# A change to a kernel

A Trainium2 kernel in Tile. Each change is traced through the code before it is run; then its result is given, and at the end why.

## The inputs

From the reference program:

~~~python
D_MODEL = 1024
BATCH = 1
SEQ = 1024
DEPTH = 1
HEAD_DIM = 64
DIL_GROUPS = ((128, 1), (512, 4), (2048, 16))
N_DIL_GROUPS = 3
A_HEADS_PER_GROUP = 4
A_HEADS = N_DIL_GROUPS * A_HEADS_PER_GROUP
A_WIDTH = A_HEADS * HEAD_DIM
A_OUT = A_HEADS_PER_GROUP * HEAD_DIM
SB_HEADS = 8
SB_WIDTH = SB_HEADS * HEAD_DIM
BLOCK = 128
ROPE_THETA = 10000.0
MEM_LEN = 256
X_HEADS = 4
X_HEAD_DIM = 128
X_WIDTH = X_HEADS * X_HEAD_DIM
D_FF = ((8 * D_MODEL // 3 + 127) // 128) * 128
CONV_WIDTH = 3
EPS = 1e-6
IN_COLS = 3 * A_WIDTH + 3 * SB_WIDTH + 2 * D_MODEL
kernel_name = "hybrid_dilated_stickbreak_gated_block"
_drawn_inputs = setup_inputs
def setup_inputs(seed: int = 0) -> dict:
    key = jax.random.key(seed)
    ks = jax.random.split(key, 20)
    f32 = jnp.float32
    def w(k, shape, fan_in):
        return jax.random.normal(k, shape, f32) * (fan_in ** -0.5)
    def gain(k, shape):
        return 1.0 + 0.02 * jax.random.normal(k, shape, f32)
    L = DEPTH
    return {
        "x": jax.random.normal(ks[0], (BATCH, SEQ, D_MODEL), f32),
        "mem": jax.random.normal(ks[1], (BATCH, MEM_LEN, D_MODEL), f32),
        "ln_mix_g": gain(ks[2], (L, D_MODEL)),
        "w_in": w(ks[3], (L, D_MODEL, IN_COLS), D_MODEL),
        "b_gate": 0.02 * jax.random.normal(ks[4], (L, 2 * D_MODEL), f32),
        "w_branch_a": w(ks[5], (L, A_OUT, D_MODEL), A_OUT),
        "w_branch_b": w(ks[6], (L, SB_WIDTH, D_MODEL), SB_WIDTH),
        "w_out": w(ks[7], (L, D_MODEL, D_MODEL), D_MODEL),
        "ln_x_g": gain(ks[8], (L, D_MODEL)),
        "ln_mem_g": gain(ks[9], (L, D_MODEL)),
        "w_xq": w(ks[10], (L, D_MODEL, X_WIDTH), D_MODEL),
        "w_xkv": w(ks[11], (L, D_MODEL, 2 * X_WIDTH), D_MODEL),
        "w_xo": w(ks[12], (L, X_WIDTH, D_MODEL), X_WIDTH),
        "ln_ffn_g": gain(ks[13], (L, D_MODEL)),
        "w_up": w(ks[14], (L, D_MODEL, 2 * D_FF), D_MODEL),
        "conv_w": w(ks[15], (L, CONV_WIDTH, 2 * D_FF), CONV_WIDTH),
        "conv_b": 0.02 * jax.random.normal(ks[16], (L, 2 * D_FF), f32),
        "w_down": w(ks[17], (L, D_FF, D_MODEL), D_FF),
        "ln_f_g": gain(ks[18], (D_MODEL,)),
    }
def setup_inputs(seed=0):
    import zlib
    import numpy as np
    out = dict(_drawn_inputs(seed))
    spreads = {}
    factors = {'ln_mix_g': 5.767,
     'b_gate': 8.0,
     'ln_x_g': 8.0,
     'ln_mem_g': 8.0,
     'ln_ffn_g': 3.783,
     'conv_b': 3.973,
     'ln_f_g': 2.902}
    for name, (base, spread) in spreads.items():
        noise = np.random.default_rng([zlib.crc32(name.encode()), seed]).standard_normal(out[name].shape)
        drawn = base * np.exp(spread * noise) if base else spread * noise
        out[name] = __import__('jax').numpy.asarray(drawn.astype(out[name].dtype))
    for name, factor in factors.items():
        out[name] = (out[name] * factor).astype(out[name].dtype)
    return out
~~~

## The kernel

This version passes the check below. Parts that the changes do not touch are left out, as marked.

~~~python
from contextlib import ExitStack
import concourse.bass as bass
import concourse.tile as tile
from concourse import mybir
from concourse._compat import with_exitstack
F32 = mybir.dt.float32
F32R = mybir.dt.float32r
AF = mybir.ActivationFunctionType
ALU = mybir.AluOpType
PSUM = bass.MemoryType.PSUM
DRAM = bass.MemoryType.DRAM
P = 128
T = 1024
D = 1024
NK = D // P
HT = 512
MEM = 256
EPS = 1e-6
NEG = -1.0e30
DIL = (1, 4, 16)
NA = 6
NS = 4
# ... lines 23 to 47 stand in the diff
        raw = bp.tile([P, n], F32, tag="wr", name="wr", bufs=3)
        nc.sync.dma_start(raw, dram)
        return raw
    def split(raw):
        n = raw.shape[1]
        hi = bp.tile([P, n], F32R, tag="wh", name="wh", bufs=4)
        lo = bp.tile([P, n], F32R, tag="wl", name="wl", bufs=4)
# ... lines 55 to 62 stand in the diff
        hi = bp.tile([P, NK, HT], F32R, tag="a2h", name="a2h", bufs=2)
        lo = bp.tile([P, NK, HT], F32R, tag="a2l", name="a2l", bufs=2)
        return hi, lo
    def mm3(ps, wl, rl, first, last):
        (wh, wo), (rh, ro) = wl, rl
        nc.tensor.matmul(ps, wh, rh, start=first, stop=False)
        nc.tensor.matmul(ps, wh, ro, start=False, stop=False)
        nc.tensor.matmul(ps, wo, rh, start=False, stop=last)
    def hilo(hi, lo, ps, scale=None):
        if scale is None:
            nc.scalar.activation(hi, ps, AF.Copy)
            nc.vector.tensor_tensor(lo, ps, f(hi), op=ALU.subtract)
# ... lines 75 to 87 stand in the diff
            tp = pp.tile([P, 512], F32, tag="tr", name="trg", bufs=2)
            for i, xn in enumerate(xns):
# ... lines 90 to 100 stand in the diff
    cst = ap.tile([P, 512], F32, name="cst")
# ... lines 102 to 149 stand in the diff
            for h in range(2):
                for kk in range(4):
# ... lines 152 to 165 stand in the diff
            if dil == 1:
                nc.scalar.activation(xs[:, h * HT:(h + 1) * HT], ps[h], AF.Copy)
            else:
                nc.scalar.activation(xs.rearrange("p (r l) -> p r l", r=dil)[:, :, h * n:(h + 1) * n],
# ... lines 170 to 177 stand in the diff
        nc.vector.tensor_tensor(qb[0:64], src[64:128], f(qb[64:128]), op=ALU.subtract)
        return qa, qb
# ... lines 180 to 187 stand in the diff
            nc.gpsimd.dma_start(kh[b], kh[a])
# ... lines 189 to 201 stand in the diff
        if g not in tab:
            c = ap.tile([P, T], F32, tag="cos", name="cos")
# ... lines 204 to 209 stand in the diff
        for b in range(4):
            o = (b ^ 1) * 32
            nc.gpsimd.dma_start(xw[b * 32:(b + 1) * 32], xs[o:o + 32])
        nc.vector.tensor_tensor(xs, xs, c, op=ALU.mult)
        nc.gpsimd.tensor_tensor(xw, xw, s, op=ALU.mult)
        nc.vector.tensor_tensor(xs, xs, xw, op=ALU.add)
        return xs
    pairs = {}
    def proj_pair(p):
        st = pairs[p] = {}
        dil = DIL[p // 2] if p < NA else 1
        jq, jk, jv = (p, 6 + p, 12 + p) if p < NA else (18 + p - NA, 22 + p - NA, 26 + p - NA)
        def do_q():
            xs = evac_perm(jq, dil)
            if p < NA:
# ... lines 225 to 236 stand in the diff
        st = pairs[p]
        if g == 2:
            win, c0, n, mask, blocks = (i // 2) * 256, (i % 2) * P, P, bdiag, [i]
        else:
            nb = 8 if g == 0 else 2
            if i % nb == 0:
                win, c0, n, mask, blocks = i * P, 0, P, band[:, 128:256], [i]
            else:
                win, c0, n, mask, blocks = (i - 1) * P, 0, 256, band, [i - 1, i]
        nb = len(blocks)
        ps = pp.tile([P, 512], F32, tag="zz", name="zs", bufs=2)
        sp = ap.tile([P, 2, 256], F32, tag="kg", name="sp", bufs=4)
        ost = ap.tile([P, OW], F32, tag="ost", name="ost", bufs=3)
        nm = ap.tile([P, 2], F32, tag="nm", name="nm", bufs=3)
        for a in range(2):
            q, (kh, kl) = st["q"][a], st["k"][a]
            z = ps[:, a * 256:(a + 1) * 256]
            ql = q[:, i * P:(i + 1) * P]
            nc.tensor.matmul(z, ql, kh[:, win:win + 256], start=True, stop=False)
            nc.tensor.matmul(z, ql, kl[:, win:win + 256], start=False, stop=True)
        for a in range(2):
            nc.vector.tensor_tensor_reduce(sp[:, a, :n], ps[:, a * 256 + c0:a * 256 + c0 + n], mask, 1.0, NEG * 2,
                                           ALU.add, ALU.max, ost[:, 128 + a:129 + a])
        nc.vector.tensor_scalar(nm, ost[:, 128:130], -0.125, None, op0=ALU.mult)
        for a in range(2):
            nc.scalar.activation(sp[:, a, :n], sp[:, a, :n], AF.Exp, scale=0.125, bias=nm[:, a:a + 1],
                                 accum_out=ost[:, 130 + a:131 + a])
        tp = pp.tile([P, 512], F32, tag="tr", name="trp", bufs=2)
        for a in range(2):
            for b in range(nb):
                o = (a * nb + b) * P
                nc.tensor.transpose(tp[:, o:o + P], sp[:, a, b * P:(b + 1) * P], ident)
# ... lines 269 to 280 stand in the diff
        elif g == 1:
            r, b = i // 2, i % 2
            nc.gpsimd.dma_start(o_d.rearrange("(l r) c -> r l c", r=4)[r, b * P:(b + 1) * P, cols], ost)
        else:
            for e in range(2):
                nc.gpsimd.dma_start(o_d.rearrange("(l r) c -> r l c", r=16)[2 * i + e, :, cols],
                                    ost[e * 64:(e + 1) * 64])
    def combine(t4):
        tps = [pp.tile([P, 512], F32, tag="tr", name="trc", bufs=2) for _ in range(2)]
        for q in range(4):
            t = t4 * 4 + q
            c = ap.tile([P, 3, 2, OW], F32, tag="kg", name="cmb", bufs=4)
            nc.gpsimd.dma_start(c.rearrange("p a b c -> p (a b c)"), o_d[t * P:(t + 1) * P, :])
            m = c[:, :, :, 128:130]
            l = c[:, :, :, 130:132]
            w = ap.tile([P, 8, 2, 2], F32, tag="cw", name="cw", bufs=2)
            mx = w[:, 3]
            nc.vector.tensor_tensor(mx, m[:, 0], m[:, 1], op=ALU.max)
            nc.vector.tensor_tensor(mx, mx, m[:, 2], op=ALU.max)
            e = w[:, 0:3]
            for g in range(3):
                nc.vector.tensor_tensor(e[:, g], m[:, g], mx, op=ALU.subtract)
            nc.scalar.activation(e.rearrange("p a b c -> p (a b c)"), e.rearrange("p a b c -> p (a b c)"), AF.Exp,
                                 scale=0.125)
            el = w[:, 4:7]
            for g in range(3):
                nc.vector.tensor_tensor(el[:, g], e[:, g], l[:, g], op=ALU.mult)
            nc.vector.tensor_tensor(el[:, 0], el[:, 0], el[:, 1], op=ALU.add)
            nc.vector.tensor_tensor(el[:, 0], el[:, 0], el[:, 2], op=ALU.add)
            nc.vector.reciprocal(w[:, 7], el[:, 0])
            y = ap.tile([P, 2, 2, 64], F32, tag="ost", name="ycmb", bufs=3)
            ys = ap.tile([P, 2, 2, 64], F32, tag="at", name="yscr", bufs=4)
            for g in range(3):
                nc.vector.tensor_tensor(e[:, g], e[:, g], w[:, 7], op=ALU.mult)
                dst = y if g == 0 else ys
                for b in range(2):
                    nc.vector.tensor_tensor(dst[:, b], c[:, g, b, 0:128].rearrange("p (h d) -> p h d", h=2),
                                            e[:, g, b].unsqueeze(2).to_broadcast([P, 2, 64]), op=ALU.mult)
                if g:
                    nc.vector.tensor_tensor(y, y, ys, op=ALU.add)
            for b in range(2):
                nc.tensor.transpose(tps[b][:, q * P:(q + 1) * P], y[:, b].rearrange("p h d -> p (h d)"), ident)
        for b in range(2):
            ye = ap.tile([P, 512], F32, tag="at", name="ye", bufs=4)
            nc.scalar.activation(ye, tps[b], AF.Copy)
            nc.gpsimd.dma_start(yt_d[b, :, t4 * HT:(t4 + 1) * HT], ye)
    av_cur = {}
    def sb_unit(p, i):
        st = pairs[p]
        L = P * (i + 1)
        if i % 4 == 0:
            av_cur[p] = pp.tile([P, 512], F32, tag="av", name="avs", bufs=1)
        av = av_cur[p]
        pieces = [(0, L)] if L <= 512 else ([(0, 384), (384, 640)] if L == 640 else [(0, 512), (512, L)])
        ats = []
        for a in range(2):
            q, (kh, kl) = st["q"][a], st["k"][a]
            ql = q[:, i * P:(i + 1) * P]
            kp = ap.tile([P, T], F32, tag="kg", name="kp", bufs=4)
            gg = ap.tile([P, T], F32, tag="kg", name="gg", bufs=4)
            for c0, c1 in pieces:
                z = pp.tile([P, 512], F32, tag="zz", name="zz", bufs=2)
                n = max(c1 - c0, 256)
                nc.tensor.matmul(z[:, :n], ql, kh[:, c0:c0 + n], start=True, stop=False)
                nc.tensor.matmul(z[:, :n], ql, kl[:, c0:c0 + n], start=False, stop=True)
# ... lines 346 to 353 stand in the diff
            at = []
            for b0 in range(0, i + 1, 4):
                nb = min(4, i + 1 - b0)
                tp = pp.tile([P, 512], F32, tag="tr", name="tra", bufs=2)
                for b in range(nb):
                    nc.tensor.transpose(tp[:, b * P:(b + 1) * P], gg[:, (b0 + b) * P:(b0 + b + 1) * P], ident)
                s = ap.tile([P, 512], F32, tag="at", name="at", bufs=4)
                nc.scalar.activation(s[:, :nb * P], tp[:, :nb * P], AF.Copy)
                at.append(s)
            ats.append(at)
        for b in range(i + 1):
            for a in range(2):
                nc.tensor.matmul(av[a * 64:(a + 1) * 64, (i % 4) * P:(i % 4 + 1) * P],
                                 st["v"][:, b, a * 64:(a + 1) * 64], ats[a][b // 4][:, (b % 4) * P:(b % 4 + 1) * P],
                                 start=b == 0, stop=b == i)
        if i % 4 == 3:
            ye = ap.tile([P, 512], F32, tag="at", name="ye", bufs=4)
            nc.vector.tensor_copy(ye, av)
            nc.gpsimd.dma_start(yt_d[2 + p - NA, :, (i // 4) * HT:(i // 4 + 1) * HT], ye)
# ... lines 373 to 375 left out
    for p in range(NA + NS):
# ... lines 377 to 381 left out
        for _ in range(ng):
            gemms.append((gate, (gates.pop(0),)))
# ... lines 384 to 388 left out
            while k < ngm and k * nu <= u * ngm:
                gemms[k][0](*gemms[k][1])
                k += 1
            fn(*a)
        while k < len(gemms):
            gemms[k][0](*gemms[k][1])
            k += 1
    def quad(name):
        return [pp.tile([P, HT], F32, tag="mm", name=name, bufs=3) for _ in range(3)] + [
            pp.tile([P, HT], F32, tag="av", name=name, bufs=1)]
    def tok_gemm(th, ch, nkg, wdram, lhs, done):
        ps = quad("mmt")
        for kg in range(nkg):
            ws = list(wchunks(wdram[ch, kg]))
            lh = [lhs(2 * kg + kk) for kk in range(2)]
            for t in range(4):
                ts_ = slice(t * P, (t + 1) * P)
                for kk in range(2):
                    lhi, llo = lh[kk]
# ... lines 408 to 430 stand in the diff
    merged = [act2(), act2()]
    for m in range(NK):
        gs = []
# ... lines 434 to 440 stand in the diff
            ws += [(wh[:, c:c + P], wl[:, c:c + P]) for c in range(0, wh.shape[1], P)]
        for th in range(2):
            hs = slice(th * HT, (th + 1) * HT)
            pa = pp.tile([P, HT], F32, tag="mm", name="pa", bufs=3)
            pbr = pp.tile([P, HT], F32, tag="mm", name="pbr", bufs=3)
            for j in range(6):
                yh, yl = yT[j]
                mm3(pa if j < 2 else pbr, ws[j], (yh[:, hs], yl[:, hs]), j in (0, 2), j in (1, 5))
            ga, gb = gs[0][:, hs], gs[1][:, hs]
            nc.vector.tensor_tensor(ga, pa, ga, op=ALU.mult)
            nc.vector.tensor_tensor(gb, pbr, gb, op=ALU.mult)
            nc.vector.tensor_tensor(ga, ga, gb, op=ALU.add)
            hilo(merged[th][0][:, m], merged[th][1][:, m], ga)
    sa.close()
    hpool = ctx.enter_context(tc.tile_pool(name="hpool", bufs=1))
    h = []
    for t in range(8):
# ... lines 458 to 466 stand in the diff
            tok_gemm(th, ch, 4, w_out, lambda k: (hi[:, k], lo[:, k]), residual)
    def feat_gemm(ps, dram, n2):
        for k0, wh, wl in wchunks(dram):
# ... lines 470 to 512 stand in the diff
            for mt in range(2):
                vs = slice(hd * P, (hd + 1) * P)
                mm3(av, (VM[0][:, mt, vs], VM[1][:, mt, vs]), pl[mt], mt == 0, mt == 1)
            o.append(pair_tile("o"))
            hilo(*o[hd], av)
        for hp in range(2):
            for t in range(4):
                soft(hp, t)
            for e in range(2):
                read(hp, e)
        return o
# ... lines 524 to 556 stand in the diff
                    nc.gpsimd.tensor_copy(u[:, 0:2], carry[:, j])
                nc.scalar.activation(u[:, 2:], ps, AF.Copy)
                cw = V_CW + 3 * j
                nc.scalar.activation(y, ps, AF.Identity, scale=vec[:, cw + 2:cw + 3], bias=vec[:, V_CB + j:V_CB + j + 1])
                if th == 0:
                    nc.gpsimd.tensor_copy(carry[:, j], u[:, HT:HT + 2])
                nc.vector.scalar_tensor_tensor(y, u[:, 1:HT + 1], vec[:, cw + 1:cw + 2], y, op0=ALU.mult, op1=ALU.add)
# ... lines 564 to 591 stand in the diff
    inv = (1.0 / (np.float32(10000.0) ** (np.arange(half, dtype=np.float32) * np.float32(2.0 / 64)))).astype(np.float32)
    ang = np.arange(T, dtype=np.float32)[:, None] * inv[None, :]
    cos, sin = np.cos(ang).astype(np.float32), np.sin(ang).astype(np.float32)
    c = np.concatenate([cos, cos, cos, cos], 1).T
    s = np.concatenate([-sin, sin, -sin, sin], 1).T
    tabs = np.stack([np.stack([a.reshape(P, T // d, d).transpose(0, 2, 1).reshape(P, T) for a in (c, s)]) for d in DIL])
    a = np.arange(P)[:, None]
    k = np.arange(256)[None, :]
    dist = a - k + P
    band = np.where((dist >= 0) & (dist <= P), 0.0, NEG)
    k = np.arange(P)[None, :]
    bd = np.where((a >= k) & (a // 64 == k // 64), 0.0, NEG)
    st = np.where(k < a, 0.0, NEG)
    consts = np.concatenate([np.eye(P), band, bd, st], 1).astype(np.float32)
    return np.ascontiguousarray(tabs.astype(np.float32)), np.ascontiguousarray(consts)
def _lay_out(i):
    import numpy as np
    a = {k: np.asarray(v) for k, v in i.items()}
    c = np.ascontiguousarray
    def feat(w, nk=None):
        k, n = w.shape
        return c(w.reshape(k // P, P, n // P, P).transpose(2, 1, 0, 3).reshape(n // P, P, k))
    def tok(w):
        k, n = w.shape
        return c(w.reshape(k // 256, 2, P, n // HT, HT).transpose(3, 0, 2, 1, 4).reshape(n // HT, k // 256, P, 1024))
    def col(v):
        return v.reshape(-1, P).T
    w_in = feat(a["w_in"][0])
    w_br = c(np.concatenate([feat(a["w_branch_a"][0]), feat(a["w_branch_b"][0])], 2))
    cw = a["conv_w"][0].reshape(3, 2 * NF, P).transpose(2, 1, 0).reshape(P, -1)
    vecs = c(np.concatenate([col(a["ln_mix_g"][0]), col(a["ln_x_g"][0]), col(a["ln_mem_g"][0]), col(a["ln_ffn_g"][0]),
                             col(a["b_gate"][0]), col(a["conv_b"][0]), cw], 1))
# ... lines 624 to 630 stand in the diff
    }
def _program(arrays):
    import concourse.bacc as _bacc
    import concourse.tile as _tile
    from concourse import mybir as _mybir
    nc = _bacc.Bacc("TRN2", target_bir_lowering=False, num_devices=1)
    args = [nc.dram_tensor(f"in_{n}_dram", a.shape, _mybir.dt.from_np(a.dtype), kind="ExternalInput").ap()
            for n, a in arrays.items()]
    args.append(nc.dram_tensor("out_0_dram", (T, D), F32, kind="ExternalOutput").ap())
    with _tile.TileContext(nc, schedule_with_timeline_sim=True) as tc:
        hybrid_layer(tc, *args)
    return nc
def kernel(**inputs):
    from concourse.bass_utils import run_bass_kernel_spmd as _run
    arrays = _lay_out(inputs)
    nc = _program(arrays)
    r = _run(nc, [{f"in_{n}_dram": a for n, a in arrays.items()}], core_ids=[0])
    return r.results[0]["out_0_dram"].reshape(1, T, D)
~~~

## The check

Each version is built for the chip and then run in the instruction-level simulator with its race detector on. The run must end, and the outputs must be finite and agree with the reference within bounds. A version can fail by a data race, a semaphore race, a deadlock, NaN or inf, wrong values, a read of memory that it has not written, or a refusal by the build. The simulator fills memory that was never written with NaN and refuses most reads of bytes that still belong to an earlier tile. Tile gives a tile its slot at its first write; tiles of one tag take their slots in the order in which the code first writes them, while other ready work may be reordered; a deadlock over slots is found when the kernel is built.

## Change 1, to the kernel above

~~~diff
--- before.py
+++ after.py
@@ -23,25 +23,25 @@
 DFF = 2816
 NF = DFF // P
 OW = 132
+NST = 11
 GATES = (0, 0, 0, 0, 0, 0, 1, 1, 1)
 TAIL_MIX = 4
 V_MIX, V_X, V_MEM, V_FFN, V_BG, V_CB, V_CW, V_N = 0, 8, 16, 24, 32, 48, 92, 224
 @with_exitstack
-def hybrid_layer(ctx: ExitStack, tc: tile.TileContext, x, mem, w_in, w_br, w_out, w_xq, w_xk, w_xv, w_xo, w_up,
+def hybrid_layer(ctx: ExitStack, tc: tile.TileContext, x, xT, mem, memT, w_in, w_br, w_out, w_xq, w_xk, w_xv, w_xo, w_up,
                  w_down, vecs, ln_f, consts, tabs, out):
     nc = tc.nc
     cp = ctx.enter_context(tc.tile_pool(name="cp", bufs=1))
     dp = ctx.enter_context(tc.tile_pool(name="dp", bufs=1, space=DRAM))
     bp = ctx.enter_context(tc.tile_pool(name="bp", bufs=1))
     pp = ctx.enter_context(tc.tile_pool(name="pp", bufs=1, space=PSUM))
-    skv = ExitStack()
-    kvp = skv.enter_context(tc.tile_pool(name="kvp", bufs=1, side="right"))
     ident = cp.tile([P, P], F32, name="ident")
     vec = cp.tile([P, V_N], F32, name="vec")
-    neghalf = cp.tile([P, 1], F32, name="neghalf")
+    neghalf = cp.tile([P, 8], F32, name="neghalf")
     ga_d = dp.tile([16, P, T], F32, name="ga_d")
     yt_d = dp.tile([6, P, T], F32, name="yt_d")
     o_d = dp.tile([T, NA * OW], F32, name="o_d")
+    rs_d = dp.tile([T], F32, name="rs_d")
     def f(ap):
         return ap.bitcast(F32)
     def raw_w(dram, n=1024):
@@ -55,8 +55,8 @@
         nc.scalar.activation(hi, raw, AF.Copy)
         nc.vector.tensor_tensor(lo, raw, f(hi), op=ALU.subtract)
         return hi, lo
-    def wchunks(dram, n=1024):
-        raw = raw_w(dram, n)
+    def wchunks(dram, n=1024, raw=None):
+        raw = raw_w(dram, n) if raw is None else raw
         for c in range(0, n, 512):
             yield (c // P, ) + split(raw[:, c:min(n, c + 512)])
     def act2():
@@ -75,13 +75,8 @@
         else:
             nc.scalar.activation(hi, ps, AF.Copy, scale=scale)
             nc.vector.scalar_tensor_tensor(lo, ps, scale, f(hi), op0=ALU.mult, op1=ALU.subtract)
-    def rstd_of(xt, junk):
-        ss = bp.tile([P, 1], F32, tag="ss", name="ss", bufs=4)
-        nc.scalar.activation(junk, xt, AF.Square, accum_out=ss)
-        nc.vector.tensor_scalar(ss, ss, 1.0 / D, EPS, op0=ALU.mult, op1=ALU.add)
-        rs = bp.tile([P, 1], F32, tag="rs", name="rs", bufs=4)
-        nc.gpsimd.tensor_tensor(rs, ss, neghalf, op=ALU.pow)
-        return rs
+    def rstd(ss, n=1):
+        nc.gpsimd.tensor_tensor(ss, ss, neghalf[:, :n], op=ALU.pow)
     def transpose_gain(xns, dst, gain):
         n = len(xns)
         for k in range(NK):
@@ -90,11 +85,11 @@
                 nc.tensor.transpose(tp[:, i * P:(i + 1) * P], xn[:, k * P:(k + 1) * P], ident)
             hi, lo = dst(k)
             hilo(hi, lo, tp[:, :n * P], vec[:, gain + k:gain + k + 1])
-    def normed(xt, junk, dst=None):
-        rs = rstd_of(xt, junk)
-        dst = xt if dst is None else dst
-        nc.vector.tensor_scalar(dst, xt, rs, None, op0=ALU.mult)
-        return dst
+    def row_bcast(cols, n):
+        tp = pp.tile([P, 512], F32, tag="tr", name="trr", bufs=2)
+        for i in range(n):
+            nc.tensor.transpose(tp[:, i * P:(i + 1) * P], cols[:, i:i + 1].to_broadcast([P, P]), ident)
+        return tp
     sa = ExitStack()
     ap = sa.enter_context(tc.tile_pool(name="ap", bufs=1, side="right"))
     nc.vector.memset(neghalf, -0.5)
@@ -102,48 +97,41 @@
     band = cst[:, 0:256]
     bdiag = cst[:, 256:384]
     strict = cst[:, 384:512]
-    KT = (kvp.tile([P, 4, MEM], F32R, name="kth"), kvp.tile([P, 4, MEM], F32R, name="ktl"))
-    VM = (kvp.tile([P, 2, HT], F32R, name="vmh"), kvp.tile([P, 2, HT], F32R, name="vml"))
     nT = [act2(), act2()]
-    def junk():
-        return ap.tile([P, D], F32, tag="kg", name="junk", bufs=4)
-    mts = []
-    for t in range(2):
-        mt = ap.tile([P, D], F32, tag="kg", name="mt", bufs=4)
-        nc.sync.dma_start(mt, mem[t * P:(t + 1) * P, :])
-        mts.append(mt)
+    J0 = (0, 6, 12)
+    nc.sync.dma_start(vec, vecs)
+    raw0 = [raw_w(w_in[J0[0]])]
+    ws0 = []
+    for k in range(NK):
+        xt = ap.tile([P, T], F32, tag="xs", name="xt", bufs=4)
+        nc.sync.dma_start(xt, xT[k])
+        if k < 2:
+            raw0.append(raw_w(w_in[J0[k + 1]]))
+        for h in range(2):
+            hilo(nT[h][0][:, k], nT[h][1][:, k], xt[:, h * HT:(h + 1) * HT], vec[:, V_MIX + k:V_MIX + k + 1])
     nc.sync.dma_start(ident, consts[:, 0:P])
-    nc.sync.dma_start(vec, vecs)
-    xts = []
+    nc.sync.dma_start(cst, consts[:, P:])
+    rs8 = ap.tile([P, 8], F32, name="rs8")
     for t in range(8):
-        xt = ap.tile([P, D], F32, tag="st", name="xt", bufs=9)
-        nc.sync.dma_start(xt, x[t * P:(t + 1) * P, :])
-        xts.append(xt)
-    nc.sync.dma_start(cst, consts[:, P:])
-    mT = [ap.tile([P, 4, MEM], F32R, tag="xs", name="mT", bufs=4) for _ in range(4)]
-    transpose_gain([normed(mt, junk()) for mt in mts], lambda k: (mT[k // 4][:, k % 4], mT[2 + k // 4][:, k % 4]), V_MEM)
-    def mem_k():
-        for j in range(4):
-            ps = pp.tile([P, MEM], F32, tag="mm", name="pk", bufs=3)
-            for k0, wh, wl in wchunks(w_xk[j]):
-                for kk in range(4):
-                    k, ks = k0 + kk, slice(kk * P, (kk + 1) * P)
-                    mm3(ps, (wh[:, ks], wl[:, ks]), (mT[k // 4][:, k % 4], mT[2 + k // 4][:, k % 4]), k == 0, k == NK - 1)
-            hilo(KT[0][:, j], KT[1][:, j], ps)
-    def mem_v():
-        ps = [pp.tile([P, HT], F32, tag="mm", name="pv", bufs=3) for _ in range(2)]
-        for kg in range(4):
-            for k0, wh, wl in wchunks(w_xv[kg]):
-                k = 2 * kg + k0 // 4
-                for t in range(2):
-                    ts_ = slice(t * P, (t + 1) * P)
-                    mm3(ps[t], (mT[k // 4][:, k % 4, ts_], mT[2 + k // 4][:, k % 4, ts_]), (wh, wl), k == 0, k == NK - 1)
-        for t in range(2):
-            hilo(VM[0][:, t], VM[1][:, t], ps[t])
-    for th in range(2):
-        xns = [normed(xt, junk()) for xt in xts[4 * th:4 * th + 4]]
-        transpose_gain(xns, lambda k: (nT[th][0][:, k], nT[th][1][:, k]), V_MIX)
-        (mem_v if th else mem_k)()
+        xk = ap.tile([P, D], F32, tag="kg", name="xk", bufs=4)
+        nc.sync.dma_start(xk, x[t * P:(t + 1) * P, :])
+        nc.scalar.activation(xk, xk, AF.Square, accum_out=rs8[:, t:t + 1])
+    nc.vector.tensor_scalar(rs8, rs8, 1.0 / D, EPS, op0=ALU.mult, op1=ALU.add)
+    rstd(rs8, 8)
+    rbc = ap.tile([P, T], F32, name="rbc")
+    for q in range(2):
+        nc.vector.tensor_copy(rbc[:, q * HT:(q + 1) * HT], row_bcast(rs8[:, 4 * q:4 * q + 4], 4))
+    zsc = ap.tile([P, 2, 8], F32, name="zsc")
+    nc.vector.tensor_scalar(zsc[:, 0], rs8, 0.125, None, op0=ALU.mult)
+    nc.vector.tensor_scalar(zsc[:, 1], rs8, -0.125, None, op0=ALU.mult)
+    nc.gpsimd.dma_start(rs_d.rearrange("(t p) -> p t", p=P), rs8)
+    rs_p1 = ap.tile([P, 8], F32, name="rs_p1")
+    rs_p2 = ap.tile([P, 8], F32, name="rs_p2")
+    for r in range(4):
+        nc.gpsimd.dma_start(rs_p1[:, 2 * r:2 * r + 2], rs_d.rearrange("(c p r) -> r p c", c=2, r=4)[r])
+    for e in range(2):
+        nc.gpsimd.dma_start(rs_p2[e * 64:(e + 1) * 64], rs_d.rearrange("(l b e) -> e l b", b=8, e=2)[e])
+    rs_perm = {1: rs8, 4: rs_p1, 16: rs_p2}
     def project(j):
         ps = [pp.tile([P, HT], F32, tag="mm", name="mm", bufs=3) for _ in range(2)]
         for k0, wh, wl in wchunks(w_in[j]):
@@ -152,14 +140,32 @@
                     k, ks = k0 + kk, slice(kk * P, (kk + 1) * P)
                     mm3(ps[h], (wh[:, ks], wl[:, ks]), (nT[h][0][:, k], nT[h][1][:, k]), k == 0, k == NK - 1)
         return ps
+    def project_first():
+        bank = lambda tag, bufs: pp.tile([P, HT], F32, tag=tag, name="mm0", bufs=bufs)
+        ps = [[bank("mm", 3), bank("mm", 3)], [bank("mm", 3), bank("av", 1)], [bank("zz", 2), bank("zz", 2)]]
+        for c in range(2):
+            ws = [split(raw0[j][:, c * 512:(c + 1) * 512]) for j in range(3)]
+            for kk in range(4):
+                k, ks = 4 * c + kk, slice(kk * P, (kk + 1) * P)
+                for j in range(3):
+                    for h in range(2):
+                        mm3(ps[j][h], (ws[j][0][:, ks], ws[j][1][:, ks]), (nT[h][0][:, k], nT[h][1][:, k]), k == 0,
+                            k == NK - 1)
+        return dict(zip(J0, ps))
+    ready = project_first()
+    def projected(j):
+        return ready.pop(j) if j in ready else project(j)
+    def evac_rstd(j):
+        ps = projected(j)
+        xs = ap.tile([P, T], F32, tag="xs", name="xr", bufs=4)
+        for h in range(2):
+            hs = slice(h * HT, (h + 1) * HT)
+            nc.vector.tensor_tensor(xs[:, hs], ps[h], rbc[:, hs], op=ALU.mult)
+        return xs
     def gate(j):
-        ps = project(30 + j)
-        g = ap.tile([P, T], F32, tag="xs", name="gpre", bufs=4)
-        for h in range(2):
-            nc.scalar.activation(g[:, h * HT:(h + 1) * HT], ps[h], AF.Identity, bias=vec[:, V_BG + j:V_BG + j + 1])
-        nc.gpsimd.dma_start(ga_d[j], g)
+        nc.gpsimd.dma_start(ga_d[j], evac_rstd(30 + j))
     def evac_perm(j, dil):
-        ps = project(j)
+        ps = projected(j)
         xs = ap.tile([P, T], F32, tag="xs", name="xs", bufs=4)
         n = HT // dil
         for h in range(2):
@@ -170,8 +176,8 @@
                                      ps[h].rearrange("p (l r) -> p r l", r=dil), AF.Copy)
         return xs
     def q_stacks(src):
-        qa = ap.tile([P, T], F32R, tag="st", name="qa", bufs=9)
-        qb = ap.tile([P, T], F32R, tag="st", name="qb", bufs=9)
+        qa = ap.tile([P, T], F32R, tag="st", name="qa", bufs=NST)
+        qb = ap.tile([P, T], F32R, tag="st", name="qb", bufs=NST)
         nc.scalar.activation(qa[0:64], src[0:64], AF.Copy)
         nc.scalar.activation(qb[64:128], src[64:128], AF.Copy)
         nc.vector.tensor_tensor(qa[64:128], src[0:64], f(qa[0:64]), op=ALU.subtract)
@@ -180,8 +186,8 @@
     def k_stacks(src):
         res = []
         for lo, hi in ((0, 64), (64, 128)):
-            kh = ap.tile([P, T], F32R, tag="st", name="kh", bufs=9)
-            kl = ap.tile([P, T], F32R, tag="st", name="kl", bufs=9)
+            kh = ap.tile([P, T], F32R, tag="st", name="kh", bufs=NST)
+            kl = ap.tile([P, T], F32R, tag="st", name="kl", bufs=NST)
             a, b = slice(lo, hi), slice(64 - lo, 128 - lo)
             nc.scalar.activation(kh[a], src[a], AF.Copy)
             nc.vector.tensor_tensor(kl[a], src[a], f(kh[a]), op=ALU.subtract)
@@ -189,13 +195,14 @@
             nc.gpsimd.dma_start(kl[b], kl[a])
             res.append((kh, kl))
         return res
-    def v_tokens(xs):
+    def v_tokens(xs, rs):
         v = ap.tile([P, 8, P], F32, tag="v", name="v", bufs=2)
         for q in range(2):
             tp = pp.tile([P, 512], F32, tag="tr", name="trv", bufs=2)
             for i in range(4):
                 nc.tensor.transpose(tp[:, i * P:(i + 1) * P], xs[:, (4 * q + i) * P:(4 * q + i + 1) * P], ident)
-            nc.vector.tensor_copy(v[:, 4 * q:4 * q + 4, :].rearrange("p a b -> p (a b)"), tp)
+            nc.vector.tensor_tensor(v[:, 4 * q:4 * q + 4, :], tp.rearrange("p (a b) -> p a b", a=4),
+                                    rs[:, 4 * q:4 * q + 4].unsqueeze(2).to_broadcast([P, 4, P]), op=ALU.mult)
         return v
     tab = {}
     def rope(xs, g):
@@ -204,6 +211,10 @@
             s = ap.tile([P, T], F32, tag="sin", name="sin")
             nc.sync.dma_start(c, tabs[g, 0])
             nc.sync.dma_start(s, tabs[g, 1])
+            rp = rbc.rearrange("p (l r) -> p r l", r=DIL[g])
+            for tb in (c, s):
+                tv = tb.rearrange("p (r l) -> p r l", r=DIL[g])
+                nc.vector.tensor_tensor(tv, tv, rp, op=ALU.mult)
             tab[g] = (c, s)
         c, s = tab[g]
         xw = ap.tile([P, T], F32, tag="xs", name="xw", bufs=4)
@@ -225,12 +236,14 @@
                 rope(xs, p // 2)
             st["q"] = q_stacks(xs)
         def do_k():
-            xs = evac_perm(jk, dil)
             if p < NA:
+                xs = evac_perm(jk, dil)
                 rope(xs, p // 2)
+            else:
+                xs = evac_rstd(jk)
             st["k"] = k_stacks(xs)
         def do_v():
-            st["v"] = v_tokens(evac_perm(jv, dil))
+            st["v"] = v_tokens(evac_perm(jv, dil), rs_perm[dil])
         return [do_q, do_k, do_v]
     def dil_unit(p, i):
         g = p // 2
@@ -269,12 +282,15 @@
         pt = ap.tile([P, 512], F32, tag="at", name="pt", bufs=4)
         nc.scalar.activation(pt[:, :2 * nb * P], tp[:, :2 * nb * P], AF.Copy)
         av = pp.tile([P, 512], F32, tag="av", name="avd", bufs=1)
-        for a in range(2):
-            for b in range(nb):
+        for b in range(nb):
+            for a in range(2):
                 o = (a * nb + b) * P
-                nc.tensor.matmul(av[:, a * 64:(a + 1) * 64], pt[:, o:o + P], st["v"][:, blocks[b], a * 64:(a + 1) * 64],
+                nc.tensor.matmul(av[a * 64:(a + 1) * 64, 0:P], st["v"][:, blocks[b], a * 64:(a + 1) * 64], pt[:, o:o + P],
                                  start=b == 0, stop=b == nb - 1)
-        nc.vector.tensor_copy(ost[:, 0:128], av[:, 0:128])
+        ot = ap.tile([P, P], F32, tag="ot", name="ot", bufs=2)
+        nc.scalar.activation(ot, av[:, 0:P], AF.Copy)
+        nc.tensor.transpose(av[:, P:2 * P], ot, ident)
+        nc.vector.tensor_copy(ost[:, 0:128], av[:, P:2 * P])
         cols = slice(p * OW, (p + 1) * OW)
         if g == 0:
             nc.gpsimd.dma_start(o_d[i * P:(i + 1) * P, cols], ost)
@@ -346,8 +362,8 @@
                 n = c1 - c0
                 if c1 == L:
                     nc.vector.tensor_tensor(z[:, n - P:n], z[:, n - P:n], strict, op=ALU.add)
-                nc.scalar.activation(kp[:, c0:c1], z[:, :n], AF.Sigmoid, scale=-0.125)
-                nc.scalar.activation(gg[:, c0:c1], z[:, :n], AF.Sigmoid, scale=0.125)
+                nc.scalar.activation(kp[:, c0:c1], z[:, :n], AF.Sigmoid, scale=zsc[:, 1, i:i + 1])
+                nc.scalar.activation(gg[:, c0:c1], z[:, :n], AF.Sigmoid, scale=zsc[:, 0, i:i + 1])
             rev = kp[:, L - 1::-1] if L == T else kp[:, 0:L][:, ::-1]
             nc.vector.tensor_tensor_scan(rev, rev, rev, 1.0, op0=ALU.mult, op1=ALU.bypass)
             nc.vector.tensor_tensor(gg[:, 0:L - 1], gg[:, 0:L - 1], kp[:, 1:L], op=ALU.mult)
@@ -408,23 +424,37 @@
                     mm3(ps[t], (lhi[:, ts_], llo[:, ts_]), ws[kk][1:], kg == 0 and kk == 0, kg == nkg - 1 and kk == 1)
         for t in range(4):
             done(4 * th + t, ch, ps[t])
+    ssq = {}
     def residual(t, ch, ps):
         hs = h[t][:, ch * HT:(ch + 1) * HT]
         nc.vector.tensor_tensor(hs, ps, hs, op=ALU.add)
-    def norm_T(th, gain, pool):
+        if ch == 0:
+            ssq[t] = bp.tile([P, 2], F32, tag="ss", name="ss", bufs=16)
+        ss = ssq[t]
+        nc.scalar.activation(ps, hs, AF.Square, accum_out=ss[:, ch:ch + 1])
+        nc.vector.tensor_scalar(ss[:, ch:ch + 1], ss[:, ch:ch + 1], 1.0 / D, ss[:, 0:1] if ch else EPS, op0=ALU.mult,
+                                op1=ALU.add)
+        if ch:
+            rstd(ss[:, 1:2])
+    def norm_T(th, gain, scaled):
         hi, lo = act2()
         xns = []
         for t in range(4 * th, 4 * th + 4):
-            xn = pool.tile([P, D], F32, tag="xb", name="xn", bufs=8)
-            xns.append(normed(h[t], xn, xn))
+            rs = ssq[t][:, 1:2]
+            if scaled:
+                xn = xp.tile([P, D], F32, tag="xb", name="xn", bufs=NXB)
+                nc.vector.tensor_scalar(xn, h[t], rs, None, op0=ALU.mult)
+                xns.append(xn)
+            else:
+                xns.append(h[t])
+                nc.vector.tensor_scalar(rs, rs, XS, None, op0=ALU.mult)
         transpose_gain(xns, lambda k: (hi[:, k], lo[:, k]), gain)
         return hi, lo
     yT = []
     for j in range(6):
         raw = raw_w(yt_d[j])
-        tag, nb = ("st", 9) if j < 4 else ("xs", 4)
-        hi = ap.tile([P, T], F32R, tag=tag, name="yh", bufs=nb)
-        lo = ap.tile([P, T], F32R, tag=tag, name="yl", bufs=nb)
+        hi = ap.tile([P, T], F32R, tag="st", name="yh", bufs=NST)
+        lo = ap.tile([P, T], F32R, tag="st", name="yl", bufs=NST)
         nc.scalar.activation(hi, raw, AF.Copy)
         nc.vector.tensor_tensor(lo, raw, f(hi), op=ALU.subtract)
         yT.append((hi, lo))
@@ -434,7 +464,7 @@
         for j in (m, 8 + m):
             g = ap.tile([P, T], F32, tag="kg", name="g", bufs=4)
             nc.sync.dma_start(g, ga_d[j])
-            nc.scalar.activation(g, g, AF.Sigmoid)
+            nc.scalar.activation(g, g, AF.Sigmoid, bias=vec[:, V_BG + j:V_BG + j + 1])
             gs.append(g)
         ws = []
         for _, wh, wl in wchunks(w_br[m], 768):
@@ -458,9 +488,54 @@
         ht = hpool.tile([P, D], F32, name=f"h{t}")
         nc.gpsimd.dma_start(ht, x[t * P:(t + 1) * P, :])
         h.append(ht)
-    sx = ExitStack()
-    xp = sx.enter_context(tc.tile_pool(name="xp", bufs=1, side="right"))
+    xp = ctx.enter_context(tc.tile_pool(name="xp", bufs=1, side="right"))
     XS = P ** -0.5
+    NXB = 14
+    NEARLY = 2
+    carry = xp.tile([P, 2 * NF, 2], F32, name="carry")
+    gF = xp.tile([P, D], F32, name="gF")
+    nc.gpsimd.dma_start(gF, bass.AP(tensor=ln_f.tensor, offset=ln_f.offset, ap=[[0, P], [1, D]]))
+    def slot(shape, dt, name):
+        return xp.tile(shape, dt, tag="xb", name=name, bufs=NXB)
+    KV = {}
+    def mem_kv():
+        KT = KV["k"] = (slot([P, 4, MEM], F32R, "kth"), slot([P, 4, MEM], F32R, "ktl"))
+        VM = KV["v"] = (slot([P, 2, HT], F32R, "vmh"), slot([P, 2, HT], F32R, "vml"))
+        mh = [slot([P, 4, MEM], F32R, "mh") for _ in range(2)]
+        ml = [slot([P, 4, MEM], F32R, "ml") for _ in range(2)]
+        for c in range(2):
+            mr = slot([P, 4, MEM], F32, "mr")
+            nc.gpsimd.dma_start(mr, memT[c])
+            for kk in range(4):
+                g = V_MEM + 4 * c + kk
+                hilo(mh[c][:, kk], ml[c][:, kk], mr[:, kk], vec[:, g:g + 1])
+        rsm = xp.tile([P, 2], F32, name="rsm")
+        for t in range(2):
+            mt = slot([P, D], F32, "mt")
+            nc.gpsimd.dma_start(mt, mem[t * P:(t + 1) * P, :])
+            nc.scalar.activation(mt, mt, AF.Square, accum_out=rsm[:, t:t + 1])
+        nc.vector.tensor_scalar(rsm, rsm, 1.0 / D, EPS, op0=ALU.mult, op1=ALU.add)
+        rstd(rsm, 2)
+        rbm = slot([P, MEM], F32, "rbm")
+        nc.vector.tensor_copy(rbm, row_bcast(rsm, 2)[:, :MEM])
+        for j in range(4):
+            ps = pp.tile([P, MEM], F32, tag="mm", name="pk", bufs=3)
+            for k0, wh, wl in wchunks(w_xk[j]):
+                for kk in range(4):
+                    k, ks = k0 + kk, slice(kk * P, (kk + 1) * P)
+                    mm3(ps, (wh[:, ks], wl[:, ks]), (mh[k // 4][:, k % 4], ml[k // 4][:, k % 4]), k == 0, k == NK - 1)
+            kf = slot([P, MEM], F32, "kf")
+            nc.vector.tensor_tensor(kf, ps, rbm, op=ALU.mult)
+            hilo(KT[0][:, j], KT[1][:, j], kf)
+        ps = [pp.tile([P, HT], F32, tag="mm", name="pv", bufs=3) for _ in range(2)]
+        for kg in range(4):
+            for k0, wh, wl in wchunks(w_xv[kg]):
+                k = 2 * kg + k0 // 4
+                for t in range(2):
+                    ts_ = slice(t * P, (t + 1) * P)
+                    mm3(ps[t], (mh[k // 4][:, k % 4, ts_], ml[k // 4][:, k % 4, ts_]), (wh, wl), k == 0, k == NK - 1)
+        for t in range(2):
+            hilo(VM[0][:, t], VM[1][:, t], ps[t], rsm[:, t:t + 1])
     def w_out_half(th):
         hi, lo = merged[th]
         for ch in range(2):
@@ -470,43 +545,46 @@
             for kk in range(4):
                 k, ks = k0 + kk, slice(kk * P, (kk + 1) * P)
                 mm3(ps, (wh[:, ks], wl[:, ks]), (n2[0][:, k], n2[1][:, k]), k == 0, k == NK - 1)
-    def pair_tile(name, tag="xb", bufs=8):
-        t = xp.tile([P, 2, HT], F32R, tag=tag, name=name, bufs=bufs)
+    def pair_tile(name):
+        t = slot([P, 2, HT], F32R, name)
         return t[:, 0], t[:, 1]
     def xq_half(n2):
         q = []
         for j in range(4):
             ps = pp.tile([P, HT], F32, tag="mm", name="pq", bufs=3)
             feat_gemm(ps, w_xq[j], n2)
-            q.append(pair_tile("q", "q", 6))
+            q.append(pair_tile("q"))
             hilo(*q[j], ps)
         return q
-    def x_att(q):
+    def x_att(th, q):
         o, pts = [], {}
+        KT, VM = KV["k"], KV["v"]
         def soft(hp, t):
             ts_ = slice(t * P, (t + 1) * P)
             z = pp.tile([P, 2, MEM], F32, tag="zz", name="zx", bufs=2)
             for e in range(2):
                 hd = 2 * hp + e
                 mm3(z[:, e], (q[hd][0][:, ts_], q[hd][1][:, ts_]), (KT[0][:, hd], KT[1][:, hd]), True, True)
+            sc = ssq[4 * th + t][:, 1:2]
             sm = xp.tile([P, 3, 2], F32, tag="sm", name="sm", bufs=4)
             nc.vector.reduce_max(sm[:, 0], z, axis=mybir.AxisListType.X)
-            nc.vector.tensor_scalar(sm[:, 0], sm[:, 0], -XS, None, op0=ALU.mult)
-            pr = xp.tile([P, 2, MEM], F32, tag="pr", name="pr", bufs=4)
+            nc.vector.tensor_scalar(sm[:, 0], sm[:, 0], sc, -1.0, op0=ALU.mult, op1=ALU.mult)
+            if t % 2 == 0:
+                pts[hp, t // 2] = slot([P, 2, 2, MEM], F32, "pr")
+            pr = pts[hp, t // 2][:, t % 2]
             for e in range(2):
-                nc.scalar.activation(pr[:, e], z[:, e], AF.Exp, scale=XS, bias=sm[:, 0, e:e + 1],
+                nc.scalar.activation(pr[:, e], z[:, e], AF.Exp, scale=sc, bias=sm[:, 0, e:e + 1],
                                      accum_out=sm[:, 1, e:e + 1])
             nc.vector.reciprocal(sm[:, 2], sm[:, 1])
             for e in range(2):
                 nc.vector.tensor_scalar(pr[:, e], pr[:, e], sm[:, 2, e:e + 1], None, op0=ALU.mult)
-            pts[hp, t] = pr
         def read(hp, e):
             hd = 2 * hp + e
             pl = []
             for mt in range(2):
                 tp = pp.tile([P, 512], F32, tag="tr", name="trx", bufs=2)
                 for t in range(4):
-                    nc.tensor.transpose(tp[:, t * P:(t + 1) * P], pts[hp, t][:, e, mt * P:(mt + 1) * P], ident)
+                    nc.tensor.transpose(tp[:, t * P:(t + 1) * P], pts[hp, t // 2][:, t % 2, e, mt * P:(mt + 1) * P], ident)
                 pl.append(pair_tile("pt"))
                 hilo(*pl[mt], tp)
             av = pp.tile([P, HT], F32, tag="zz", name="avx", bufs=2)
@@ -524,33 +602,19 @@
     def xo_half(th, o):
         for ch in range(2):
             tok_gemm(th, ch, 2, w_xo, lambda k: o[k], residual)
-    w_out_half(0)
-    n2 = [norm_T(0, V_X, xp)]
-    w_out_half(1)
-    n2.append(norm_T(1, V_X, xp))
-    q0 = xq_half(n2[0])
-    o0 = x_att(q0)
-    q1 = xq_half(n2[1])
-    o1 = x_att(q1)
-    xo_half(0, o0)
-    n3 = [norm_T(0, V_FFN, xp)]
-    xo_half(1, o1)
-    n3.append(norm_T(1, V_FFN, xp))
-    sx.close()
-    skv.close()
-    mp = ctx.enter_context(tc.tile_pool(name="mp", bufs=1, side="right"))
-    carry = mp.tile([P, 2 * NF, 2], F32, name="carry")
-    gF = mp.tile([P, D], F32, name="gF")
-    nc.gpsimd.dma_start(gF, bass.AP(tensor=ln_f.tensor, offset=ln_f.offset, ap=[[0, P], [1, D]]))
-    def up_half(th):
-        acts = []
-        for fi in range(NF):
+    def up_pair(th, fp, acts):
+        if fp < NEARLY:
+            a2 = xp.tile([P, 2, HT], F32, tag="act", name="act", bufs=NEARLY)
+        else:
+            a2 = slot([P, 2, HT], F32, "act")
+        for e in range(2):
+            fi = 2 * fp + e
             ys = []
             for j in (fi, NF + fi):
                 ps = pp.tile([P, HT], F32, tag="mm", name="pu", bufs=3)
                 feat_gemm(ps, w_up[j], n3[th])
-                u = mp.tile([P, HT + 2], F32, tag="u", name="u", bufs=2)
-                y = mp.tile([P, HT], F32, tag="y", name="y", bufs=4)
+                u = xp.tile([P, HT + 2], F32, tag="u", name="u", bufs=2)
+                y = xp.tile([P, HT], F32, tag="y", name="y", bufs=4)
                 if th == 0:
                     nc.gpsimd.memset(u[:, 0:2], 0.0)
                 else:
@@ -564,28 +628,49 @@
                 nc.vector.scalar_tensor_tensor(y, u[:, 0:HT], vec[:, cw:cw + 1], y, op0=ALU.mult, op1=ALU.add)
                 ys.append(y)
             nc.scalar.activation(ys[0], ys[0], AF.Silu)
-            a = mp.tile([P, HT], F32, tag="act", name="act", bufs=NF)
-            nc.vector.tensor_tensor(a, ys[0], ys[1], op=ALU.mult)
-            acts.append(a)
-        return acts
-    def final(t, ch, ps):
-        residual(t, ch, ps)
-        if ch == 0:
-            return
-        junk = mp.tile([P, D], F32, tag="fo", name="fo", bufs=2)
-        rs = rstd_of(h[t], junk)
-        nc.vector.scalar_tensor_tensor(junk, h[t], rs, gF, op0=ALU.mult, op1=ALU.mult)
-        nc.sync.dma_start(out[t * P:(t + 1) * P, :], junk)
+            nc.vector.tensor_tensor(a2[:, e], ys[0], ys[1], op=ALU.mult)
+            acts.append(a2[:, e])
     def down_half(th, acts):
+        fo = bp.tile([P, 4, D], F32, tag="a2h", name="fo", bufs=2)
         def lhs(k):
-            hi = mp.tile([P, HT], F32R, tag="ah", name="ah", bufs=3)
-            lo = mp.tile([P, HT], F32R, tag="al", name="al", bufs=3)
-            hilo(hi, lo, acts[k])
-            return hi, lo
+            hl = pair_tile("ahl")
+            hilo(*hl, acts[k])
+            return hl
+        def final(t, ch, ps):
+            residual(t, ch, ps)
+            hs = slice(ch * HT, (ch + 1) * HT)
+            ft = fo[:, t % 4]
+            nc.vector.tensor_tensor(ft[:, hs], h[t][:, hs], gF[:, hs], op=ALU.mult)
+            if ch:
+                rs = ssq[t][:, 1:2]
+                nc.vector.tensor_scalar(ft[:, 0:HT], ft[:, 0:HT], rs, None, op0=ALU.mult)
+                nc.scalar.activation(ft[:, HT:], ft[:, HT:], AF.Copy, scale=rs)
+                nc.sync.dma_start(out[t * P:(t + 1) * P, :], ft)
         for ch in range(2):
             tok_gemm(th, ch, NF // 2, w_down, lhs, final)
-    for th in range(2):
-        down_half(th, up_half(th))
+    NP_ = NF // 2
+    w_out_half(0)
+    n2 = [norm_T(0, V_X, False)]
+    mem_kv()
+    q0 = xq_half(n2[0])
+    o0 = x_att(0, q0)
+    w_out_half(1)
+    n2.append(norm_T(1, V_X, False))
+    xo_half(0, o0)
+    n3 = [norm_T(0, V_FFN, True)]
+    q1 = xq_half(n2[1])
+    o1 = x_att(1, q1)
+    acts = [[], []]
+    for fp in range(NEARLY):
+        up_pair(0, fp, acts[0])
+    xo_half(1, o1)
+    n3.append(norm_T(1, V_FFN, True))
+    for fp in range(NEARLY, NP_):
+        up_pair(0, fp, acts[0])
+    down_half(0, acts[0])
+    for fp in range(NP_):
+        up_pair(1, fp, acts[1])
+    down_half(1, acts[1])
 def _tables():
     import numpy as np
     half = 32
@@ -624,7 +709,8 @@
     tabs, consts = _tables()
     xkv = a["w_xkv"][0]
     return {
-        "x": c(a["x"][0]), "mem": c(a["mem"][0]), "w_in": w_in, "w_br": w_br, "w_out": tok(a["w_out"][0]),
+        "x": c(a["x"][0]), "xT": c(a["x"][0].T.reshape(NK, P, T)), "mem": c(a["mem"][0]),
+        "memT": c(a["mem"][0].reshape(MEM, 2, 4, P).transpose(1, 3, 2, 0)), "w_in": w_in, "w_br": w_br, "w_out": tok(a["w_out"][0]),
         "w_xq": feat(a["w_xq"][0]), "w_xk": feat(xkv[:, :512]), "w_xv": tok(xkv[:, 512:])[0],
         "w_xo": tok(a["w_xo"][0]), "w_up": feat(a["w_up"][0]), "w_down": tok(a["w_down"][0]),
         "vecs": vecs, "ln_f": c(a["ln_f_g"]), "consts": consts, "tabs": tabs,
~~~

### Trace

1. Hunks in order.
 - Header: `NST = 11`, new inputs `xT` and `memT`, pool `kvp` removed, `neghalf` becomes [P, 8], DRAM tile `rs_d`.
 - `wchunks` may take a raw tile. `rstd` and `row_bcast` replace `rstd_of` and `normed`.
 - Prologue: `nT` comes straight from `xT` (tags `xs`, `wr`). `rs8`, `rbc`, `zsc`, `rs_p1` and `rs_p2` are new; the mem K/V work moves later.
 - `project_first` uses PSUM tags `mm`, `av`, `zz`; `evac_rstd` and `gate` change.
 - Stacks use `st` with `bufs=NST`. `v_tokens` scales and `rope` scales its tables.
 - `dil_unit`: the `av` product is transposed, with new tag `ot`. `sb_unit`: per-query sigmoid scale.
 - `residual`/`norm_T`: `ss` has 16 bufs. `yT`: all tiles go to tag `st`. Gate bias moves to the sigmoid.
 - Tail: one pool `xp`, tag `xb` with 14 slots, `mem_kv`, `up_pair`, `fo` in `a2h`, and a new phase order. Host layouts are added.

2. Prologue weights. `raw0` takes three `wr` tiles (j = 0, 6, 12) out of 3. Does `split` run out of `wh` (4)? At c=0 it takes 3. At c=1 the first takes the fourth slot and the second reuses j=0's, whose last matmul is already written in code. No cycle. `vec` is loaded before the first `hilo`, and `ident` before `row_bcast`.

3. PSUM in `project_first`: mm 3, av 1, zz 2, beside tr 2, is 8 banks of 2 KiB, exactly PSUM. Each group has its own bank, so no `start` clears another's bits. The keys (0, 6, 12) are pair 0's `jq`, `jk`, `jv`. The order in which the driver loop drains them lies partly in left-out lines, so that part stays open.

4. Permuted rstd. For dil 4, position i*128+p holds token ((i%2)*128+p)*4 + i//2. `"(c p r) -> r p c"` puts c*512+4p+r in column 2r+c, which matches. For dil 16 the token is 16l+2b+e, matching `"(l b e) -> e l b"` on partitions 64e+l. `row_bcast` gives out[i, j] = cols[j], as `rbc` needs. The DMAs that read `rs_d` depend on the one that writes it. The Trainium skill's DMA page says that a shared queue does not order them, but the DRAM tile is tracked, so the completion wait is generated. The wait closes this.

5. Scaling. Dilated q and k both get rstd through the tables `tv`. Stick-breaking k gets it in `evac_rstd`, and its q through `zsc[:, 0, i:i+1]`, a [P, 1] scale for query block i. V gets `rs_perm[dil]`. The gate bias is added after rstd, inside the sigmoid, with the same `V_BG + j`. The values agree.

6. `dil_unit` product. The stationary operand `st["v"][:, blk, 64 cols]` and moving `pt[:, o:o+P]` give [d, query] on partitions 64a to 64a+63. The two interleaved groups lie in quadrants 0-1 and 2-3. The PSUM page puts the clearing region at bank × quadrants written, so a=1's start spares a=0. The later transpose into `av[:, P:2P]` needs `ot`, made from the finished `av[:, 0:P]`. Order follows from data.

7. Tag `st` after the unit phase. The lines are `for j in range(6):` with `hi = ap.tile([P, T], F32R, tag="st", name="yh", bufs=NST)` and the same for `yl`. By hand:
 - j=0 takes 2 slots, j=1 makes 4, j=2 makes 6, j=3 makes 8, j=4 makes 10.
 - j=5 takes the 11th for `yh`; its `yl` is tile number 12.
 The old code placed j<4 (8 tiles) in `st` of 9 and j=4, 5 (4 tiles) in `xs` of 4, so 12 tiles had 13 slots. Now 12 tiles have 11. Can any be released before the twelfth is written?

8. Releases of `yT`. Each `m` in `range(NK)` runs `for j in range(6)` with `yh, yl = yT[j]` and `mm3(pa if j < 2 else pbr, ws[j], (yh[:, hs], yl[:, hs]), ...)` for both th. So `yh` and `yl` of j=0 are last read at m=7, th=1. At m=0, th=0, the j=5 `mm3` already reads `yl` of j=5, and it closes the `pbr` group (`j in (1, 5)`). That group must finish before `gb` is formed and its `mm` bank returned. Each m takes two `pbr` tiles out of the 3 bufs of `mm`, and each of them needs `yl` of j=5 in the same way, so m=7 cannot be reached with m=0's `pbr` unfinished.

9. The cycle: the first write of the twelfth tile waits for one of eleven live tiles. Each of those waits for its m=7 matmuls, and they stand behind the m=0 matmul that reads the twelfth tile. Even when every q/k stack has been released, the count is 12 against 11. Reordering other work cannot supply a slot, because all twelve are live together. Tile gives slots at first write, so the build meets this cycle.

10. Space for the unit phase, in bytes. bp: 12288+8192+8192+32768+32768, plus 512 for `ss` at 32 each, is 94720. cp is 1440. ap: cst, rbc and small tiles about 6336, kg and xs 32768, st 45056, v 8192, tables 8192, at 8192, ost 3072 (the slot is sized by `ycmb`), ot 1024, nm and cw about 352, giving 113184. The total is 209344 against about 212,800. It fits.

11. Tail space. xp: carry 352, gF 4096, xb 57344, act 8192, u about 4160, y 8192, small 160, or 82496. With hpool 32768, bp 94720 and cp 1440 the total is 211424, under about 212,800 by about 1,400. It fits, narrowly.

12. Tail slots. In `x_att`, K/V 4, q 2, pr 2, o 2 and pt 2 peak near 12 of 14. At `down_half`, nine `act` slots leave 5 for `ahl`, with 2 needed per kg. `a2h` goes merged, n2, n3, fo, and each is written after an older one's last read: `n3[0]` follows `xq_half(n2[0])`, and `fo` follows all of `up_pair(0, ...)`. `ss` with 16 bufs covers two residual stages, and `x_att(1)` still reads w_out's entries 4..7. No second cycle.

13. Weighing. The scaling, permutation, PSUM and space checks close. The fault in steps 7 to 9 holds on every schedule and comes while the kernel is built, before any value is computed. The forecast is a deadlock over the slots of tag `st`, at the `yl` tile of j=5.

Verdict before the run: it deadlocks (chance of passing: 3 in 100).

### Result

The version deadlocked.

~~~text
DeadlockException: Deadlock detected!
Tile g_6999 (needed by I-7000, InstDMACopy from kernel.py::466) is waiting for a slot of tag 'kg' of pool 'ap' (bufs=4); all of that tag's slots are held by g_6867, g_6870, g_6933, g_6936.
Tile yl_6860 (needed by I-6862, InstTensorTensor from kernel.py::459) is waiting for a slot of tag 'st' of pool 'ap' (bufs=11); all of that tag's slots are held by yh_6829, yh_6835, yh_6841, yh_6847, yh_6853, yh_6859, yl_6830, yl_6836, yl_6842, yl_6848, yl_6854.
Tile wr_7137 (needed by I-7138, InstDMACopy from kernel.py::49) is waiting for a slot of tag 'wr' (without tag= or offset=, a tile's tag is its name) of pool 'bp' (bufs=3); all of that tag's slots are held by wr_6857, wr_7005, wr_7071.
Tile wh_7011 (needed by I-7013, InstActivation from kernel.py::55) is waiting for a slot of tag 'wh' (without tag= or offset=, a tile's tag is its name) of pool 'bp' (bufs=4); all of that tag's slots are held by wh_6879, wh_6941, wh_6945, wh_7007.
Tile pa_6974 (needed by I-6976, InstMatmult from kernel.py::68) is waiting for a slot of tag 'mm' of pool 'pp' (bufs=3); all of that tag's slots are held by pbr_6884, pbr_6909, pbr_6950.
If the tiles on a line above must be live at the same time, raise bufs= for their tag or give some of them another tag.
  line 732, in kernel: nc = _program(arrays)
  line 726, in _program: with _tile.TileContext(nc, schedule_with_timeline_sim=True) as tc:
~~~

## Trying a fix

Steps 7 to 9 found it: `yl_6860` is the twelfth `yT` tile, and the six `yh` and five `yl` named hold `st` (bufs=11). The other waits follow. A repair can supply a twelfth slot; `xs` has four free after the units and gates, while a larger `NST` exceeds step 10's space.

~~~diff
--- before.py
+++ after.py
@@ -454,6 +454,7 @@
     for j in range(6):
         raw = raw_w(yt_d[j])
-        hi = ap.tile([P, T], F32R, tag="st", name="yh", bufs=NST)
-        lo = ap.tile([P, T], F32R, tag="st", name="yl", bufs=NST)
+        tag, nb = ("st", NST) if j < 5 else ("xs", 4)
+        hi = ap.tile([P, T], F32R, tag=tag, name="yh", bufs=nb)
+        lo = ap.tile([P, T], F32R, tag=tag, name="yl", bufs=nb)
         nc.scalar.activation(hi, raw, AF.Copy)
         nc.vector.tensor_tensor(lo, raw, f(hi), op=ALU.subtract)
~~~

Now ten `yT` tiles use 11 `st` slots and two use 4 `xs` slots, whose earlier tiles all end with the projections and gates. Both tags keep their 4096-byte slots, so step 10's total stays. The hidden risk is the tail: `x_att` holds four `q` tiles, not the two of step 12, so `xb` peaks at K/V 4, q 4, pr 2, pt 2, o 2, which is exactly 14. That should still fit, and the values look right. Chance of passing: 85 in 100.

The patched version passed the check.

The run confirms that ten `yT` tiles fit in `st` and the j=5 pair in `xs`; it was not run on a chip. The forecast's "peaks at" 14 is false. Only `soft(0, t)` reads q[0] and q[1], so at `read` K/V 4, q 2, pr 2, pt 2 and o 2 make 12. The patch cures the fault and gives up only the move of j=5 to `st`.

## Why change 1 failed

A tag gives out only `bufs` slots, and a waiting tile needs one holder released. The rule comes from the check's description and the message.

Before the change, the line `tag, nb = ("st", 9) if j < 4 else ("xs", 4)` protected these writes: eight tiles had nine slots and four tiles had four. The change raised `st` by two slots but moved four more tiles into it.

On a chip. The build stops while the instructions are being ordered, so no program exists and nothing reaches a chip.

The trace in hindsight. The forecast was right. Step 7 decided it with the count of tiles against slots, and steps 8 and 9 closed the cycle. Step 3 left the drain order of `project_first`'s banks open because driver lines are left out; the patched version passed, so that order does not block the build. The same pass agrees with steps 10 and 11 that the space suffices, and with step 12 that no second cycle follows.

To carry over. When a change moves tiles that stay live together to another tag, count all of them against that tag's `bufs`, and check whether the last one written is needed before the first can be released.
